# A change to a kernel

A Trainium2 kernel in Tile. Each change is traced through the code before it is run; then its result is given, and at the end why.

## The inputs

From the reference program:

~~~python
D_MODEL = 1024
BATCH = 1
SEQ = 256
DEPTH = 4
DEC_BATCH = 1
DEC_SEQ = 64
PAST_LEN = 256
CHUNK = 64
N_MIXERS = 3
N_RET = (DEPTH + 2) // 3
N_POOL = (DEPTH + 1) // 3
N_ATT = DEPTH // 3
D_FF = 2816
EPS = 1e-6
RET_HEADS = 4
RET_DK = D_MODEL // RET_HEADS
RET_DV = 2 * D_MODEL // RET_HEADS
ROPE_BASE = 10000.0
POOL_WINDOWS = (2, 4, 8, 16)
POOL_GROUPS = 4
POOL_GC = D_MODEL // POOL_GROUPS
POOL_BUF = 15
ATT_HEADS = 16
ATT_HD = D_MODEL // ATT_HEADS
LEFT_CHUNKS = 8
BAND_ROWS = LEFT_CHUNKS * CHUNK
REL_MIN = -(CHUNK - 1)
REL_MAX = 256
REL_SIZE = REL_MAX - REL_MIN + 1
NEG_INF = -1e30
kernel_name = 'hybrid_streaming_encoder_step'
F32 = jnp.float32
_drawn_inputs = setup_inputs
def setup_inputs(seed: int = 0) -> dict:
    key = jax.random.key(seed)
    ks = jax.random.split(key, 26)
    def nrm(k, shape, scale):
        return jax.random.normal(k, shape, F32) * scale
    wc = min(BAND_ROWS, PAST_LEN)
    d = D_MODEL
    return {
        'x_prompt': nrm(ks[0], (BATCH, SEQ, d), 1.0),
        'x_sample': nrm(ks[1], (DEC_BATCH, DEC_SEQ, d), 1.0),
        'c_prompt': nrm(ks[2], (BATCH, d), 1.0),
        'c_sample': nrm(ks[3], (DEC_BATCH, d), 1.0),
        'state_ret': nrm(ks[4], (N_RET, DEC_BATCH, RET_HEADS, RET_DK, RET_DV), 0.5),
        'state_pool': nrm(ks[5], (N_POOL, DEC_BATCH, POOL_BUF, d), 1.0),
        'cache_att_k': nrm(ks[6], (N_ATT, DEC_BATCH, wc, ATT_HEADS, ATT_HD), 1.0),
        'cache_att_v': nrm(ks[7], (N_ATT, DEC_BATCH, wc, ATT_HEADS, ATT_HD), 1.0),
        'norm_g': 1.0 + nrm(ks[8], (DEPTH, 3, d), 0.02),
        'ada_w': nrm(ks[9], (DEPTH, d, 9 * d), 0.5 * d ** -0.5),
        'ada_b': nrm(ks[10], (DEPTH, 9 * d), 0.02),
        'ffn1_w_in': nrm(ks[11], (DEPTH, d, 2 * D_FF), d ** -0.5),
        'ffn1_w_out': nrm(ks[12], (DEPTH, D_FF, d), D_FF ** -0.5),
        'ffn2_w_in': nrm(ks[13], (DEPTH, d, 2 * D_FF), d ** -0.5),
        'ffn2_w_out': nrm(ks[14], (DEPTH, D_FF, d), D_FF ** -0.5),
        'ret_w_in': nrm(ks[15], (N_RET, d, 6 * d), d ** -0.5),
        'ret_w_out': nrm(ks[16], (N_RET, 2 * d, d), (2 * d) ** -0.5),
        'ret_gn_g': 1.0 + nrm(ks[17], (N_RET, RET_HEADS, RET_DV), 0.02),
        'pool_w': nrm(ks[18], (N_POOL, POOL_GROUPS, POOL_GC, POOL_GC), POOL_GC ** -0.5),
        'pool_b': nrm(ks[19], (N_POOL, d), 0.02),
        'pool_scale': 1.0 + nrm(ks[20], (N_POOL, d), 0.02),
        'att_w_qkv': nrm(ks[21], (N_ATT, d, 3 * d), d ** -0.5),
        'att_w_o': nrm(ks[22], (N_ATT, d, d), d ** -0.5),
        'att_q_g': 1.0 + nrm(ks[23], (N_ATT, ATT_HD), 0.02),
        'att_k_g': 1.0 + nrm(ks[24], (N_ATT, ATT_HD), 0.02),
        'att_rel_bias': nrm(ks[25], (N_ATT, ATT_HEADS, REL_SIZE), 0.5),
    }
def setup_inputs(seed=0):
    import zlib
    import numpy as np
    out = dict(_drawn_inputs(seed))
    spreads = {}
    factors = {'cache_att_k': 2.8, 'ret_gn_g': 8.0, 'pool_b': 4.746, 'pool_scale': 8.0, 'att_q_g': 8.0}
    for name, (base, spread) in spreads.items():
        noise = np.random.default_rng([zlib.crc32(name.encode()), seed]).standard_normal(out[name].shape)
        drawn = base * np.exp(spread * noise) if base else spread * noise
        out[name] = __import__('jax').numpy.asarray(drawn.astype(out[name].dtype))
    for name, factor in factors.items():
        out[name] = (out[name] * factor).astype(out[name].dtype)
    return out
~~~

## The kernel

This version passes the check below. Parts that the changes do not touch are left out, as marked.

~~~python
import heapq
from collections import deque
from contextlib import ExitStack
import numpy as np
import concourse.bass as bass
import concourse.tile as tile
from concourse import mybir
from concourse._compat import with_exitstack
F32 = mybir.dt.float32
F32R = mybir.dt.float32r
I32 = mybir.dt.int32
AF = mybir.ActivationFunctionType
ALU = mybir.AluOpType
AX = mybir.AxisListType
PSUM = bass.MemoryType.PSUM
P = 128
D = 1024
KT = D // P
NP_, NS = 256, 64
NT = NP_ + NS
SEQS = ((0, NP_), (NP_, NT))
TOKT = ((0, 128), (128, 256), (256, 320))
NB = NT + 2
NPOOL = NB + 16
DEPTH = 4
DFF = 2816
FT = DFF // P
EPS = 1e-6
RH, RDK, RDV = 4, 256, 512
WINDOWS = (2, 4, 8, 16)
NBUF = 15
NPAIR = 8
HD = 64
REL_MIN, REL_MAX = -63, 256
NEG = -1e30
GAMMA = [1.0 - 2.0 ** (-5.0 - h) for h in range(RH)]
SUBS = []
for _i in range(DEPTH):
    SUBS += [("ffn1", _i), (("ret", "pool", "att")[_i % 3], _i), ("ffn2", _i)]
PE_STEP=1
ROOM_IN = {"ffn": 0.4, "ret": 0.1, "poo": 0.0, "att": 0.0}
# ... lines 42 to 47 stand in the diff
    out = []
    if kind in ("ffn1", "ffn2"):
        wi, wo = kind + "_w_in", kind + "_w_out"
        for m in range(FT):
            for kt in range(KT):
                out.append((wi, layer, kt, m * P))
                out.append((wi, layer, kt, DFF + m * P))
        for m in range(KT):
            for kt in range(FT):
                out.append((wo, layer, kt, m * P))
    elif kind == "ret":
        for h in range(RH):
            for base, n, w in ((0, 2, RDK), (D, 2, RDK), (2 * D, 4, RDV), (4 * D, 4, RDV)):
                for m in range(n):
                    for kt in range(KT):
                        out.append(("ret_w_in", j, kt, base + h * w + m * P))
        out += [("ret_w_out", j, kt, m * P) for m, kt in out_order(4 * RH, 12)]
    elif kind == "pool":
        for g in range(4):
            for kt in range(2):
                for m in range(2):
                    out.append(("pool_w", (j, g), kt, m * P))
    else:
        for hp, part in att_columns():
            for base in ((0, D), (2 * D,))[part]:
                for kt in range(KT):
                    out.append(("att_w_qkv", j, kt, base + hp * P))
        out += [("att_w_o", j, kt, m * P) for m, kt in out_order(NPAIR, 6)]
    return out
def out_order(nk, early):
    out = [(m, kt) for kts in (range(early), range(early, nk)) for m in range(4) for kt in kts]
    return out + [(m, kt) for m in range(4, KT) for kt in range(nk)]
def att_columns():
    late = (NPAIR - 3, NPAIR - 2, NPAIR - 1)
    out = []
    for hp in range(NPAIR):
        out += [(hp, 0)] if hp in late else [(hp, 0), (hp, 1)]
    return out + [(hp, 1) for hp in late]
def chunk_starts(subs):
    starts, n = [], 0
    for kind, layer in subs:
        starts.append(n)
        n += len(sub_tiles(kind, layer)) // 8
    return starts, n
def ada_plan(subs):
    starts, total = chunk_starts(subs)
    due, room = {}, [0.0] * total
    for n, (kind, layer) in enumerate(subs):
# ... lines 96 to 108 left out
    for v in order:
        if got[due[v] - 2] >= done + KT:
            for t in range(KT):
                done += 1
                c = max(1, int(np.searchsorted(got, done - 1e-6)) - 1)
                plan.setdefault(c, []).append(("d", v, t))
        else:
            on_pe.append(v)
    at = 1.0
    for i, v in enumerate(on_pe):
        rest = min((due[u] - 2 - at) / (KT / PE_STEP * (k + 1)) for k, u in enumerate(on_pe[i:]))
        for kt in range(0, KT, PE_STEP):
            plan.setdefault(int(at), []).append(("a", v, kt))
            at += max(0.0, rest)
    return plan
def ada_layout(subs):
    return {v: what for todo in ada_plan(subs).values() for what, v, _ in todo} | {0: "a", 1: "a"}
class Consts:
    def __init__(self):
        self.at, self.parts, self.n = {}, [], 0
    def add(self, name, a):
        a = np.asarray(a, np.float32).reshape(P, -1)
        self.at[name] = (self.n, self.n + a.shape[1])
        self.parts.append(a)
        self.n += a.shape[1]
def constants():
    c = Consts()
    c.add("ident", np.eye(P))
# ... lines 137 to 139 left out
    c.add("blk", blk)
    c.add("ones", np.ones((P, 1)))
    own = (np.arange(P) >= NP_ - NPOOL + P) & (np.arange(P) < NT - NPOOL + P)
    c.add("own", own)
    c.add("rest", ~own)
    return c
def tables():
    c = Consts()
    half = RDK // 2
    inv = np.float32(10000.0) ** (-np.arange(half, dtype=np.float32) / np.float32(half))
    ang = np.arange(NT, dtype=np.float32)[None, :] * inv.astype(np.float32)[:, None]
    c.add("cos", np.cos(ang.astype(np.float64)))
    c.add("sin", np.sin(ang.astype(np.float64)))
# ... lines 153 to 156 left out
    c.add("dec", dec)
    kd = np.stack([g[:, :, 0] ** (255 - np.arange(P)[:, None]), g[:, :, 0] ** (127 - np.arange(P)[:, None]),
                   g[:, :, 0] ** np.maximum(63 - np.arange(P)[:, None], 0)], axis=2) / 16.0
    c.add("kdec", kd)
    c.add("qdec", np.broadcast_to(g ** (np.arange(NS) + 1.0)[None, None, :], (P, RH, NS)))
    return c
def windows():
    out = np.zeros((P, 4, 448))
    for g, w in enumerate(WINDOWS):
# ... lines 166 to 170 left out
        for i in range(NS):
            c = 384 + i
            for p in range(i - w + 1, i + 1):
                row = first + NP_ + p if p >= 0 else first + NB + NBUF + p
# ... lines 175 to 177 left out
CONSTS, TABLES = constants(), tables()
class Stream:
    def __init__(self, k, subs):
        self.k, self.nc = k, k.nc
        self.plan = ada_plan(subs)
        _, self.total = chunk_starts(subs)
# ... lines 184 to 186 left out
        for n in range(self.total):
            todo = self.plan.get(n, [])
            if n + AHEAD < self.total:
                self.units.append(("m", n + AHEAD))
# ... lines 191 to 196 left out
        for _ in range(NRAW):
            self.load()
    def load(self):
# ... lines 200 to 203 left out
        t = self.k.raw.tile([P, 1024], F32, tag="raw", name="raw")
        src = self.k.wmain[u[1]] if u[0] == "m" else self.k.wada[u[1], u[2]]
        self.nc.sync.dma_start(out=t, in_=src)
        self.loaded.append((u, t))
# ... lines 208 to 211 left out
    def split_hi(self, c):
        if c < self.total:
            t = self.take(("m", c))
            hi = self.k.split.tile([P, 1024], F32R, tag="hi", name="hi")
            self.nc.scalar.activation(out=hi, in_=t, func=AF.Copy)
            self.split_t[c] = [hi, t]
    def split_lo(self, c):
        if c < self.total:
            hi, t = self.split_t[c]
            lo = self.k.split.tile([P, 1024], F32R, tag="lo", name="lo")
            self.nc.vector.tensor_tensor(out=lo, in0=t, in1=hi.bitcast(F32), op=ALU.subtract)
            self.load()
            self.split_t[c][1] = lo
    def next_tile(self):
        return self.next_tiles(1)
    def next_tiles(self, n):
# ... lines 228 to 242 left out
        hi, lo = self.split_t[self.chunk]
        s = slice(self.pos * P, (self.pos + n) * P)
        self.pos += n
        return hi[:, s], lo[:, s]
class Kernel:
    def __init__(self, ctx, tc, a, subs):
        self.tc, self.nc, self.a = tc, tc.nc, a
        self.subs = subs
# ... lines 251 to 264 stand in the diff
            t = one.tile(shape, F32, tag=name, name=name)
            self.nc.sync.dma_start(out=t, in_=a[name])
            return t
        nc = self.nc
        self.ct = load("ct", [P, KT, 2])
        self.x = load("xt", [P, KT, NT])
# ... lines 271 to 275 left out
        def load_late():
            tab = load("tab", [P, TABLES.n])
            self.vecs = load("vecs", [P, 52])
            def const(name, *dims):
                lo, hi = TABLES.at[name]
                ap = tab[:, lo:hi]
# ... lines 282 to 284 left out
            self.qdec = const("qdec", RH, NS)
# ... lines 286 to 288 left out
        self.xh = one.tile([P, KT, NPOOL], F32R, tag="xh", name="xh")
        self.xl = one.tile([P, KT, NPOOL], F32R, tag="xl", name="xl")
        self.rx = one.tile([P, NPOOL], F32, tag="rx", name="rx")
        self.acc = one.tile([P, 384], F32, tag="acc", name="acc")
        self.cpad = one.tile([P, KT, 32], F32, tag="cpad", name="cpad")
        nc.vector.memset(self.rx, 1.0)
        nc.vector.memset(self.acc, 0.0)
        nc.vector.memset(self.cpad, 0.0)
        self.modv = {}
        self.ada_ps = None
    def mm3(self, out, hi, lo, xh, xl, start, stop):
        t = self.nc.tensor
# ... lines 301 to 319 stand in the diff
        v = self.nc.vector
        y = self.small.tile([P, n], F32, tag=f"y{n}", name="y")
        hm = self.small.tile([P, n], F32, tag=f"hm{n}", name="hm")
        t = self.small.tile([P, n], F32, tag=f"nt{n}", name="nt")
        v.tensor_scalar(out=y.bitcast(I32), in0=m.bitcast(I32), scalar1=-0.5, scalar2=1597463007.0,
                        op0=ALU.mult, op1=ALU.add)
        v.tensor_scalar(out=hm, in0=m, scalar1=-0.5, scalar2=None, op0=ALU.mult)
        for _ in range(3):
            v.tensor_tensor(out=t, in0=y, in1=hm, op=ALU.mult)
            v.tensor_tensor(out=t, in0=t, in1=y, op=ALU.mult)
            v.scalar_tensor_tensor(out=y, in0=t, scalar=1.5, in1=y, op0=ALU.add, op1=ALU.mult)
        return y
    def at(self, delay, f):
        self.queued += 1
        heapq.heappush(self.queue, (self.now + delay, self.queued, f))
    def after_norm(self, delay, f):
        self.at(max(delay, self.rx_at - self.now), f)
# ... lines 337 to 343 left out
    def ada_pe(self, v, kts):
        nc = self.nc
        for kt in kts:
# ... lines 347 to 353 left out
        if kts[-1] == KT - 1:
            tr = self.small.tile([P, KT, 32], F32, tag="adat", name="adat", bufs=1)
# ... lines 356 to 358 left out
    def ada_dve(self, v, i):
# ... lines 360 to 363 left out
        for s in range(2):
            nc.vector.scalar_tensor_tensor(out=self.junk, in0=t, scalar=1.0, in1=self.cb[:, s], op0=ALU.mult,
                                           op1=ALU.mult, accum_out=self.modv[v][:, i, s:s + 1])
# ... lines 367 to 369 left out
    def ada_end(self, v, o, src):
# ... lines 371 to 373 left out
        tt.tensor_tensor(out=o, in0=src, in1=self.ada_b[:, v].to_broadcast(dims), op=ALU.add)
        kind = self.subs[n][0]
        if what == 1:
            tt.scalar_tensor_tensor(out=o, in0=o, scalar=1.0, in1=self.norm_g[:, n].to_broadcast(dims),
                                    op0=ALU.add, op1=ALU.mult)
        elif what == 2 and kind in ("ffn1", "ffn2"):
            tt.tensor_scalar(out=o, in0=o, scalar1=0.5, scalar2=None, op0=ALU.mult)
        self.modv[v] = o
    def operand_hi(self, n, t):
        g = self.modv[3 * n + 1]
        for s, (b, e) in enumerate(SEQS):
            self.nc.scalar.activation(out=self.xh[:, t, b:e], in_=self.x[:, t, b:e], func=AF.Copy,
                                      scale=g[:, t, s:s + 1])
    def operand_lo(self, n, t):
        g = self.modv[3 * n + 1]
        for s, (b, e) in enumerate(SEQS):
            self.nc.vector.scalar_tensor_tensor(
# ... lines 391 to 397 stand in the diff
        if t:
            self.nc.vector.tensor_tensor(out=self.acc[:, 0:NT], in0=self.acc[:, 0:NT], in1=sq[:, 0:NT], op=ALU.add)
    def shift_columns(self, n):
        nc = self.nc
        b = self.modv[3 * n]
        nc.scalar.activation(out=self.xh[:, :, NT:NB], in_=b, func=AF.Copy)
        nc.vector.tensor_tensor(out=self.xl[:, :, NT:NB], in0=b, in1=self.xh[:, :, NT:NB].bitcast(F32), op=ALU.subtract)
    def rstd(self, cols):
        ps = self.wk.tile([P, 512], F32, tag="wk", name="stat")
        for k, (b, e) in enumerate(cols):
            self.nc.tensor.matmul(out=ps[:, k:k + 1], lhsT=self.acc[:, b:e], rhs=self.ones, start=True, stop=True)
        m = self.small.tile([P, 3], F32, tag="m3", name="m3")
        self.nc.vector.tensor_scalar(out=m, in0=ps[:, 0:3], scalar1=1.0 / D, scalar2=EPS, op0=ALU.mult, op1=ALU.add)
        return self.rsqrt(m, 3)
    def begin(self):
        nc = self.nc
        st = {}
        def stat():
            st["y"] = self.rstd(tuple((P * k, P * k + P) for k in range(3)))
        def spread():
            y = st["y"]
            ps = self.wk.tile([P, 512], F32, tag="wk", name="rps")
            for k, (b, e) in enumerate(TOKT):
                nc.tensor.matmul(out=ps[:, b:e], lhsT=y[:, k:k + 1].to_broadcast([P, P]), rhs=self.ident[:, 0:e - b],
                                 start=True, stop=True)
            nc.vector.tensor_copy(out=self.rx[:, 0:NT], in_=ps[:, 0:NT])
        self.at(5, stat)
        self.at(8, spread)
        self.rx_at = self.now + 8
    def residual(self, n, m, ps, gain=None):
        nc = self.nc
        self.finish_operand()
        g = self.modv[3 * n + 2] if gain is None else gain
        for s, (b, e) in enumerate(SEQS):
            nc.vector.scalar_tensor_tensor(out=self.x[:, m, b:e], in0=ps[:, b:e], scalar=g[:, m, s:s + 1],
                                           in1=self.x[:, m, b:e], op0=ALU.mult, op1=ALU.add)
        self.after_residual(n, m)
    def after_residual(self, n, m):
# ... lines 436 to 439 left out
        sq = self.square(m)
        def rest():
            self.operand_lo(n + 1, m)
            self.add_square(m, sq)
        self.unfinished = rest
        if m == KT - 1:
            self.finish_operand()
        else:
            self.at(1, self.finish_operand)
    def finish_operand(self):
        f, self.unfinished = self.unfinished, None
        if f is not None:
            f()
    def project(self, ps, ncol=NB):
# ... lines 454 to 491 stand in the diff
                    if n + 1 < len(self.subs):
                        self.shift_columns(n + 1)
# ... lines 494 to 500 stand in the diff
        with self.tc.tile_pool(name=f"ret{n}", bufs=2) as rp:
            y1 = [None] * (4 * RH)
            self.begin()
            for h in range(RH):
                self.retention_head(rp, j, h, y1)
            self.out_projection(n, 4 * RH, 12, y1)
    def retention_head(self, rp, j, h, y1):
        nc, a = self.nc, self.a
        q, k, v, g, o, on = [], [], [], [], [], []
# ... lines 510 to 526 stand in the diff
            v_(out=r0, in0=r0, in1=r1, op=ALU.subtract)
            v_(out=z0, in0=z0, in1=self.sin, op=ALU.mult)
            v_(out=z1, in0=z1, in1=self.cos, op=ALU.mult)
            v_(out=r1, in0=z0, in1=z1, op=ALU.add)
            z[:] = [r0, r1]
        def halves(t):
            return ((0, P, 0),) if t < 2 else ((0, NS, 0), (0, NS, NS))
        def k_rows(ts):
            ps = wk()
            for i, t in enumerate(ts):
# ... lines 537 to 540 left out
            for i, t in enumerate(ts):
                for b, e, o in halves(t):
                    nc.scalar.activation(out=kd[o:o + e, t, :], in_=ps[b:e, 256 * i:256 * i + 256], func=AF.Copy,
                                         scale=self.kdec[b:e, h, t:t + 1])
        def v_rows(t):
            b, e = TOKT[t]
            ps = wk()
            for i in range(4):
                nc.tensor.transpose(out=ps[0:e - b, P * i:P * i + P], in_=v[i][:, b:e], identity=self.ident)
            for b, e, o in halves(t):
                nc.scalar.activation(out=vt[o:o + e, t, :], in_=ps[b:e, :], func=AF.Copy)
        def scores():
            ps = wk()
            for out, kb, ke, qb, qe in ((ps[:, 0:256], 0, 128, 0, 256), (ps[:, 256:384], 128, 256, 128, 256),
                                        (ps[0:NS, 384:448], 256, 320, 256, 320)):
                for d in range(2):
                    nc.tensor.matmul(out=out, lhsT=k[d][:, kb:ke], rhs=q[d][:, qb:qe], start=d == 0, stop=d == 1)
            nc.vector.tensor_tensor(out=sd[:, 0:256], in0=ps[:, 0:256], in1=self.dec[:, h, :], op=ALU.mult)
            nc.vector.tensor_tensor(out=sd[:, 256:384], in0=ps[:, 256:384], in1=self.dec[:, h, 0:128], op=ALU.mult)
            nc.vector.tensor_tensor(out=sd[0:NS, 384:448], in0=ps[0:NS, 384:448], in1=self.dec[0:NS, h, 0:NS],
                                    op=ALU.mult)
            for d in range(2):
                nc.vector.tensor_tensor(out=qd[:, d], in0=q[d][:, NP_:NT], in1=self.qdec[:, h, :], op=ALU.mult)
        def attend(t):
# ... lines 565 to 567 left out
            ps = wk()
            pairs = (((sd[:, 0:128], vt[:, 0]),), ((sd[:, 128:256], vt[:, 0]), (sd[:, 256:384], vt[:, 1])),
                     ((qd[:, 0], s0[:, 0]), (qd[:, 1], s0[:, 1]), (sd[0:NS, 384:448], vt[0:NS, 2])))[t]
            for i, (w, x) in enumerate(pairs):
                nc.tensor.matmul(out=ps[0:r, :], lhsT=w, rhs=x, start=i == 0, stop=i == len(pairs) - 1)
            o.append(ps)
            st = self.small.tile([P, 6], F32, tag="bn", name="bn")
            nc.vector.bn_stats(out=st[0:r], in_=ps[0:r, :])
            nc.vector.bn_aggr(out=mv[0:r, t, :], in_=st[0:r])
        def group_norm():
            m = self.small.tile([P, 3], F32, tag="gnm", name="gnm")
            nc.vector.tensor_scalar(out=m, in0=mv[:, :, 1], scalar1=EPS, scalar2=None, op0=ALU.add)
            y = self.rsqrt(m, 3)
            nb = self.small.tile([P, 3], F32, tag="gnb", name="gnb")
            nc.vector.scalar_tensor_tensor(out=nb, in0=mv[:, :, 0], scalar=-1.0, in1=y, op0=ALU.mult, op1=ALU.mult)
            for t, (b, e) in enumerate(TOKT):
                r = e - b
                u = rp.tile([P, RDV], F32, tag="on", name="on", bufs=3)
                nc.scalar.activation(out=u[0:r], in_=o[t][0:r, :], func=AF.Identity, scale=y[0:r, t:t + 1],
                                     bias=nb[0:r, t:t + 1])
                on.append(u)
        def gate(i):
            ps = wk()
            for t, (b, e) in enumerate(TOKT):
# ... lines 592 to 598 stand in the diff
        def state_prompt(d):
# ... lines 600 to 606 stand in the diff
            ps = [wk(), wk()]
            for d in range(2):
# ... lines 609 to 621 stand in the diff
            nonlocal s0
            s0 = rp.tile([P, 2, RDV], F32, tag="s0", name="s0", bufs=1)
# ... lines 624 to 637 stand in the diff
        self.at(9, group_norm)
        last = h == RH - 1
        for i in range(4):
            self.at(13 + (1 if last else 2) * i, lambda i=i: gate(i))
# ... lines 642 to 649 stand in the diff
            hi, lo = self.stream.next_tile()
            if i == 0 and n + 1 < len(self.subs):
                self.shift_columns(n + 1)
# ... lines 653 to 661 stand in the diff
        nc, a = self.nc, self.a
        v = nc.vector
        cols = ((0, P), (P, 2 * P), (NPOOL - P, NPOOL))
        with self.tc.tile_pool(name=f"pool{n}", bufs=1) as pp:
            def one(name, shape):
                return pp.tile(shape, F32, tag=name, name=name)
            g, b = self.modv[3 * n + 1], self.modv[3 * n]
# ... lines 669 to 672 left out
            nc.scalar.activation(out=self.xh[:, :, NB:NPOOL], in_=buf, func=AF.Copy)
            v.tensor_tensor(out=self.xl[:, :, NB:NPOOL], in0=buf, in1=self.xh[:, :, NB:NPOOL].bitcast(F32),
                            op=ALU.subtract)
            gain, add = one("gain", [P, KT, 2]), one("add", [P, KT, 2])
            rows = one("rows", [P, KT, 2, NBUF])
            for s, (_, e) in enumerate(SEQS):
                v.tensor_tensor(out=gain[:, :, s], in0=self.modv[3 * n + 2][:, :, s], in1=self.vecs[:, 40:48],
                                op=ALU.mult)
                v.tensor_tensor(out=add[:, :, s], in0=gain[:, :, s], in1=self.vecs[:, 32:40], op=ALU.mult)
                nc.scalar.activation(out=rows[:, :, s], in_=self.x[:, :, e - NBUF:e], func=AF.Copy)
            u = [one(f"u{t}", [P, D]) for t in range(3)]
# ... lines 684 to 691 stand in the diff
                        c = 4 * q + 2 * i + kt
                        for t, (c0, c1) in enumerate(cols):
                            self.mm3(ps[t, q][:, 256 * i:256 * i + 256], self.xh[:, c, c0:c1], self.xl[:, c, c0:c1],
                                     hi, lo, kt == 0, kt == 1)
                if q == 0:
                    y = self.rstd(cols)
                    v.tensor_tensor(out=y[:, 2:3], in0=y[:, 2:3], in1=self.own, op=ALU.mult)
                    v.tensor_tensor(out=y[:, 2:3], in0=y[:, 2:3], in1=self.rest, op=ALU.add)
                    for m in range(KT):
                        for s, (c0, c1) in enumerate(SEQS):
                            nc.gpsimd.tensor_scalar(out=self.x[:, m, c0:c1], in0=self.x[:, m, c0:c1],
                                                    scalar1=add[:, m, s:s + 1], scalar2=None, op0=ALU.add)
            if n + 1 < len(self.subs):
                self.shift_columns(n + 1)
            for t in range(3):
                nc.scalar.activation(out=u[t][:, 0:512], in_=ps[t, 0], func=AF.Copy, scale=y[:, t:t + 1])
# ... lines 708 to 714 stand in the diff
                self.residual(n, m, po, gain)
            rp = self.wk.tile([P, 512], F32, tag="wk", name="rps")
            for t, (c0, c1) in enumerate(TOKT):
                o = c0 - cols[t][0]
                nc.tensor.matmul(out=rp[:, c0:c1], lhsT=y[:, t:t + 1].to_broadcast([P, P]),
                                 rhs=self.ident[:, o:o + c1 - c0], start=True, stop=True)
            full = [P, KT, NBUF]
            for s, (_, e) in enumerate(SEQS):
                r = rows[:, :, s]
                v.tensor_tensor(out=r, in0=r, in1=rp[:, None, e - NBUF:e].to_broadcast(full), op=ALU.mult)
                v.tensor_tensor(out=r, in0=r, in1=g[:, :, s:s + 1].to_broadcast(full), op=ALU.mult)
                v.tensor_tensor(out=r, in0=r, in1=b[:, :, s:s + 1].to_broadcast(full), op=ALU.add)
            nc.gpsimd.dma_start(out=a["pool_o"], in_=rows)
    def attention(self, n, layer):
        nc, a = self.nc, self.a
        with self.tc.tile_pool(name=f"att{n}", bufs=2) as ap:
            o1 = [None] * NPAIR
            self.begin()
            pairs = [self.attention_pair(ap, hp, o1) for hp in range(NPAIR)]
            for hp, part in att_columns():
                pairs[hp][part]()
            self.out_projection(n, NPAIR, 6, o1)
    def attention_pair(self, ap, hp, o1):
        nc, a = self.nc, self.a
        ts = nc.vector.tensor_scalar
        fb, fs, ck, cv, vt, pr, pt = (None,) * 7
        z = {}
        def start():
            nonlocal fb, fs, ck, cv, vt, pr, pt
            fb = ap.tile([P, 2, 384], F32, tag="fb", name="fb")
            nc.gpsimd.dma_start(out=fb, in_=a["fb"][:, hp])
            nc.gpsimd.memset(fb[0:64, :, 320:384], NEG)
            fs = ap.tile([P, NT], F32, tag="fs", name="fs")
# ... lines 748 to 769 stand in the diff
                for t, (b, e) in enumerate(TOKT):
                    c = 6 * i + 2 * t
                    for o in ((0,) if e - b == P else (0, 64)):
                        nc.tensor.matmul(out=ps[o:o + e - b, c:c + 2], lhsT=z[s][:, b:e], rhs=self.blk,
                                         start=True, stop=True)
            m = self.small.tile([P, 12], F32, tag="m12", name="m12")
            ts(out=m, in0=ps[:, 0:12], scalar1=1.0 / HD, scalar2=EPS, op0=ALU.mult, op1=ALU.add)
            y = z["y"] = self.rsqrt(m, 12)
            rq = z["rq"] = self.small.tile([P, 6], F32, tag="rq", name="rq")
            ts(out=rq, in0=y[:, 0:6], scalar1=HD ** -0.5, scalar2=None, op0=ALU.mult)
        def v_rows():
            ps = wk()
            for t, (b, e) in enumerate(TOKT):
                nc.tensor.transpose(out=ps[0:e - b, P * t:P * t + P], in_=z["v"][:, b:e], identity=self.ident)
            nc.scalar.activation(out=vt[:, 0:2].rearrange("p a b -> p (a b)"), in_=ps[:, 0:256], func=AF.Copy)
            nc.scalar.activation(out=vt[0:NS, 2], in_=ps[0:NS, 256:384], func=AF.Copy)
        def keys():
            ps = wk()
            for t, (b, e) in enumerate(TOKT):
                r = e - b
                w = z["y"][0:r, 6 + 2 * t:8 + 2 * t]
# ... lines 791 to 797 stand in the diff
            nc.gpsimd.dma_start(out=a["k_o"][hp], in_=kn)
            z["kq"] = kq
            ts(out=ck, in0=ck, scalar1=self.vecs[:, 48:49], scalar2=None, op0=ALU.mult)
        def softmax(parts):
            n = len(parts)
            nm = self.small.tile([P, n], F32, tag=f"nm{n}", name="nm")
            sm = self.small.tile([P, n], F32, tag=f"sm{n}", name="sm")
            for i, p in enumerate(parts):
                nc.vector.tensor_reduce(out=nm[:, i:i + 1], in_=p, axis=AX.X, op=ALU.max, negate=True)
                nc.scalar.activation(out=p, in_=p, func=AF.Exp, bias=nm[:, i:i + 1], accum_out=sm[:, i:i + 1])
            nc.vector.reciprocal(out=sm, in_=sm)
            for i, p in enumerate(parts):
                ts(out=p, in0=p, scalar1=sm[:, i:i + 1], scalar2=None, op0=ALU.mult)
        def scored(out, ps, rq, bias):
            nc.vector.scalar_tensor_tensor(out=out, in0=ps, scalar=rq, in1=bias, op0=ALU.mult, op1=ALU.add)
        def prompt_scores():
            q, k = z["q"], z["kq"]
            parts = []
            for e in range(2):
                ps = wk()
# ... lines 818 to 820 left out
                for t, (b, f) in enumerate(((0, 128), (128, 384))):
                    p = pr[:, 384 * e + b:384 * e + f]
                    scored(p, ps[:, b:f], z["rq"][:, 2 * t + e:2 * t + e + 1], fb[:, e, 384 - (f - b):384])
                    parts.append(p)
            softmax(parts)
        def sample_scores():
            ps = wk()
            q, k = z["q"], z["kq"]
# ... lines 829 to 832 left out
            p = pr[:, 768:1088]
# ... lines 834 to 837 left out
        def turn(e):
            ps = wk()
            src = [pr[:, c:min(c + P, 1088)] for c in range(384 * e, min(384 * e + 384, 1088), P)]
            for i, p in enumerate(src):
                r = p.shape[1]
                nc.tensor.transpose(out=ps[0:r, P * i:P * i + P], in_=p, identity=self.ident)
            if e < 2:
                nc.scalar.activation(out=pt[e], in_=ps[:, 0:384], func=AF.Copy)
            else:
                nc.scalar.activation(out=pt[e][:, 0:256], in_=ps[:, 0:256], func=AF.Copy)
                nc.scalar.activation(out=pt[e][0:NS, 256:384], in_=ps[0:NS, 256:384], func=AF.Copy)
        def values():
            ps = wk()
            for e in range(2):
                r = slice(64 * e, 64 * e + 64)
                s = pt[2].rearrange("p (t x) -> p t x", t=3)[:, :, 64 * e:64 * e + 64]
                for out, pairs in ((ps[r, 0:128], ((vt[:, 0, r], pt[e][:, 0:128]),)),
                                   (ps[r, 128:256], ((vt[:, 0, r], pt[e][:, 128:256]), (vt[:, 1, r], pt[e][:, 256:384]))),
                                   (ps[r, 256:320], ((cv[:, 0, r], s[:, 0]), (cv[:, 1, r], s[:, 1]),
                                                     (vt[0:NS, 2, r], s[0:NS, 2])))):
# ... lines 858 to 876 stand in the diff
    k = Kernel(ctx, tc, a, subs)
    nc = k.nc
    k.stream = Stream(k, subs)
    nc.scalar.activation(out=k.cpad[:, :, 0:2], in_=k.ct, func=AF.Silu)
    for t in range(KT):
        k.add_square(t, k.square(t))
# ... lines 883 to 896 left out
    nc.scalar.activation(out=k.cb, in_=k.cb, func=AF.Silu)
    for n, (kind, layer) in enumerate(subs):
# ... lines 899 to 907 left out
def kernel_body(ctx, tc, a, subs=SUBS):
    with tc.manual_schedule():
        build(ctx, tc, a, subs)
def feature_major(v, n):
    return np.ascontiguousarray(np.asarray(v).reshape(n, KT, P).transpose(2, 0, 1))
def lay_out(inputs, subs=SUBS):
    i = {k: np.asarray(v) for k, v in inputs.items()}
    f = np.float32
    tiles = [t for kind, layer in subs for t in sub_tiles(kind, layer)]
    wmain = np.empty((len(tiles) // 8, P, 8, P), f)
    for n, (w, j, kt, col) in enumerate(tiles):
# ... lines 919 to 934 left out
    fs = fb[0:NS, :, 0:NT].reshape(NS, NPAIR, 2, NT)
# ... lines 936 to 942 left out
    return {
# ... lines 944 to 952 left out
        "s0": i["state_ret"][:, 0].reshape(2, RH, 2, P, RDV).transpose(0, 1, 3, 2, 4),
        "win": windows(),
        "buf": np.concatenate([i["state_pool"][0, 0], np.zeros((1, D), f)]).reshape(16, KT, P).transpose(2, 1, 0),
        "ckt": i["cache_att_k"][0, 0].reshape(NP_, NPAIR, P).transpose(2, 1, 0),
        "cv": i["cache_att_v"][0, 0].reshape(2, P, D).transpose(1, 0, 2),
        "fb": fb.reshape(P, NPAIR, 2, 384),
        "fs": fs.transpose(2, 0, 1, 3).reshape(P, NPAIR, NT),
    }
OUTS = {
    "yt": (P, KT, NT),
    "ret_p": (2, RH, 2, P, RDV),
    "ret_s": (2, RH, 2, P, RDV),
    "pool_o": (P, KT, 2, NBUF),
    "k_o": (NPAIR, P, NT),
    "v_o": (NPAIR, P, NT),
}
def kernel(**inputs):
# ... lines 970 to 973 left out
    for name, v in lay_out(inputs).items():
        v = np.ascontiguousarray(v, dtype=np.float32)
        arrays[f"in_{name}"] = v
        a[name] = nc.dram_tensor(f"in_{name}", v.shape, F32, kind="ExternalInput").ap()
    for name, shape in OUTS.items():
        a[name] = nc.dram_tensor(f"out_{name}", shape, F32, kind="ExternalOutput").ap()
# ... lines 980 to 985 left out
    vo = got["v_o"].transpose(2, 0, 1).reshape(NT, 16, HD)
    pool = got["pool_o"].transpose(2, 3, 1, 0).reshape(2, NBUF, D)
    c = np.ascontiguousarray
    return (c(y[None, :NP_]), c(y[None, NP_:]),
            got["ret_p"].reshape(2, 1, RH, RDK, RDV), got["ret_s"].reshape(2, 1, RH, RDK, RDV),
            c(pool[None, 0:1]), c(pool[None, 1:2]),
            c(ko[None, None, :NP_]), c(vo[None, None, :NP_]), c(ko[None, None, NP_:]), c(vo[None, None, NP_:]))
~~~

## The check

Each version is built for the chip and then run in the instruction-level simulator with its race detector on. The run must end, and the outputs must be finite and agree with the reference within bounds. A version can fail by a data race, a semaphore race, a deadlock, NaN or inf, wrong values, a read of memory that it has not written, or a refusal by the build. The simulator fills memory that was never written with NaN and refuses most reads of bytes that still belong to an earlier tile. Tile gives a tile its slot at its first write; tiles of one tag take their slots in the order in which the code first writes them, while other ready work may be reordered; a deadlock over slots is found when the kernel is built.

## Change 1, to the kernel above

~~~diff
--- before.py
+++ after.py
@@ -42,6 +42,7 @@
 ROOM_OUT = {"ffn": 0.6, "ret": 0.4, "poo": 0.0, "att": 0.3}
 AHEAD = 3
 NRAW = 6
+NTWIN, NWIDE = 24, 2
 NSPLIT = AHEAD + 1
 def sub_tiles(kind, layer):
     j = layer // 3
@@ -251,14 +252,15 @@
         self.wmain, self.wada = a["wmain"], a["wada"]
         self.now, self.queued, self.queue = 0, 0, []
         self.rx_at = 0
-        self.unfinished = None
+        self.unfinished, self.half = None, None
         one = self.one = ctx.enter_context(tc.tile_pool(name="one", bufs=1))
         self.raw = ctx.enter_context(tc.tile_pool(name="raw", bufs=NRAW))
         self.split = ctx.enter_context(tc.tile_pool(name="split", bufs=NSPLIT))
         self.mod = ctx.enter_context(tc.tile_pool(name="mod", bufs=4))
         self.small = ctx.enter_context(tc.tile_pool(name="small", bufs=2))
-        self.wide = ctx.enter_context(tc.tile_pool(name="wide", bufs=48))
-        self.mm = ctx.enter_context(tc.tile_pool(name="mm", bufs=4, space=PSUM))
+        self.twin = ctx.enter_context(tc.tile_pool(name="twin", bufs=NTWIN))
+        self.wide = ctx.enter_context(tc.tile_pool(name="wide", bufs=NWIDE))
+        self.mm = ctx.enter_context(tc.tile_pool(name="mm", bufs=2, space=PSUM))
         self.wk = ctx.enter_context(tc.tile_pool(name="wk", bufs=3, space=PSUM))
         self.adap = ctx.enter_context(tc.tile_pool(name="adap", bufs=1, space=PSUM))
         def load(name, shape):
@@ -301,19 +303,32 @@
         t.matmul(out=out, lhsT=hi, rhs=xh, start=start, stop=False)
         t.matmul(out=out, lhsT=hi, rhs=xl, start=False, stop=False)
         t.matmul(out=out, lhsT=lo, rhs=xh, start=False, stop=stop)
-    def wide_t(self, name, dt=F32):
-        return self.wide.tile([P, NB], dt, tag="w", name=name)
+    def banks(self):
+        self.half = None
+        return self.mm.tile([P, 2, 512], F32, tag="mm", name="mm")
+    def bank(self):
+        if self.half is None:
+            t = self.banks()
+            self.half = t[:, 1]
+            return t[:, 0]
+        t, self.half = self.half, None
+        return t
+    def twins(self, name, dt=F32, n=2):
+        return self.twin.tile([P, n, NB], dt, tag="twin", name=name)
+    def single(self, name):
+        return self.wide.tile([P, NT], F32, tag="wide", name=name)
     def parts(self, src):
-        hi, lo = self.wide_t("ph", F32R), self.wide_t("pl", F32R)
-        self.nc.scalar.activation(out=hi[:, 0:NT], in_=src, func=AF.Copy)
-        self.nc.vector.tensor_tensor(out=lo[:, 0:NT], in0=src, in1=hi[:, 0:NT].bitcast(F32), op=ALU.subtract)
+        t = self.twins("part", F32R)
+        hi, lo = t[:, 0, 0:NT], t[:, 1, 0:NT]
+        self.nc.scalar.activation(out=hi, in_=src, func=AF.Copy)
+        self.nc.vector.tensor_tensor(out=lo, in0=src, in1=hi.bitcast(F32), op=ALU.subtract)
         return hi, lo
     def parts_later(self, src, done):
-        hi = self.wide_t("ph", F32R)
-        self.nc.scalar.activation(out=hi[:, 0:NT], in_=src, func=AF.Copy)
+        t = self.twins("part", F32R)
+        hi, lo = t[:, 0, 0:NT], t[:, 1, 0:NT]
+        self.nc.scalar.activation(out=hi, in_=src, func=AF.Copy)
         def rest():
-            lo = self.wide_t("pl", F32R)
-            self.nc.vector.tensor_tensor(out=lo[:, 0:NT], in0=src, in1=hi[:, 0:NT].bitcast(F32), op=ALU.subtract)
+            self.nc.vector.tensor_tensor(out=lo, in0=src, in1=hi.bitcast(F32), op=ALU.subtract)
             done((hi, lo))
         self.at(1, rest)
     def rsqrt(self, m, n):
@@ -391,7 +406,7 @@
                 out=self.xl[:, t, b:e], in0=self.x[:, t, b:e], scalar=g[:, t, s:s + 1],
                 in1=self.xh[:, t, b:e].bitcast(F32), op0=ALU.mult, op1=ALU.subtract)
     def square(self, t):
-        sq = self.acc if t == 0 else self.wide_t("sq")
+        sq = self.acc if t == 0 else self.single("sq")
         self.nc.scalar.activation(out=sq[:, 0:NT], in_=self.x[:, t, :], func=AF.Square)
         return sq
     def add_square(self, t, sq):
@@ -454,38 +469,37 @@
         for kt in range(KT):
             hi, lo = self.stream.next_tile()
             self.mm3(ps[:, 0:ncol], hi, lo, self.xh[:, kt, 0:ncol], self.xl[:, kt, 0:ncol], kt == 0, kt == KT - 1)
-    def normed(self, ps, name):
-        t = self.wide_t(name)
-        self.nc.vector.tensor_tensor(out=t, in0=ps[:, 0:NB], in1=self.rx[:, 0:NB], op=ALU.mult)
+    def normed(self, ps):
+        n = ps.shape[1]
+        t = self.twins("twin", n=n)
+        self.nc.vector.tensor_tensor(out=t, in0=ps[:, :, 0:NB],
+                                     in1=self.rx[:, None, 0:NB].to_broadcast([P, n, NB]), op=ALU.mult)
+        return [t[:, i] for i in range(n)]
+    def shifted(self, t, func=AF.Identity):
+        for s, (b, e) in enumerate(SEQS):
+            self.nc.scalar.activation(out=t[:, b:e], in_=t[:, b:e], func=func, bias=t[:, NT + s:NT + s + 1])
         return t
-    def shifted(self, t, func=AF.Identity, out=None):
-        out = t if out is None else out
-        for s, (b, e) in enumerate(SEQS):
-            self.nc.scalar.activation(out=out[:, b:e], in_=t[:, b:e], func=func, bias=t[:, NT + s:NT + s + 1])
-        return out
     def ffn(self, n):
         nc = self.nc
         hid = []
-        def evac(pg, pu):
-            tg, tu = self.normed(pg, "tg"), self.normed(pu, "tu")
-            self.shifted(tg, AF.Silu)
-            self.at(1, lambda: combine(tg, tu))
-        def combine(tg, tu):
-            for s, (b, e) in enumerate(SEQS):
-                nc.vector.scalar_tensor_tensor(out=tu[:, b:e], in0=tu[:, b:e], scalar=tu[:, NT + s:NT + s + 1],
-                                               in1=tg[:, b:e], op0=ALU.add, op1=ALU.mult)
-            self.parts_later(tu[:, 0:NT], hid.append)
+        def evac(ps):
+            g, u = self.normed(ps)
+            self.shifted(g, AF.Silu)
+            self.shifted(u)
+            self.at(1, lambda: combine(g[:, 0:NT], u[:, 0:NT]))
+        def combine(g, u):
+            nc.vector.tensor_tensor(out=u, in0=u, in1=g, op=ALU.mult)
+            self.parts_later(u, hid.append)
         self.begin()
         for m in range(FT):
-            pg = self.mm.tile([P, 512], F32, tag="mm", name="pg")
-            pu = self.mm.tile([P, 512], F32, tag="mm", name="pu")
+            ps = self.banks()
             for kt in range(KT):
-                for ps in (pg, pu):
+                for i in range(2):
                     hi, lo = self.stream.next_tile()
-                    self.mm3(ps[:, 0:NB], hi, lo, self.xh[:, kt, 0:NB], self.xl[:, kt, 0:NB], kt == 0, kt == KT - 1)
-            self.after_norm(1, lambda pg=pg, pu=pu: evac(pg, pu))
+                    self.mm3(ps[:, i, 0:NB], hi, lo, self.xh[:, kt, 0:NB], self.xl[:, kt, 0:NB], kt == 0, kt == KT - 1)
+            self.after_norm(1, lambda ps=ps: evac(ps))
         for m in range(KT):
-            po = self.mm.tile([P, 512], F32, tag="mm", name="po")
+            po = self.bank()
             for kt in range(FT):
                 hi, lo = self.stream.next_tile()
                 if m == 0 and kt == 0:
@@ -494,7 +508,7 @@
                 if kt >= len(hid):
                     self.flush()
                 h, l = hid[kt]
-                self.mm3(po[:, 0:NT], hi, lo, h[:, 0:NT], l[:, 0:NT], kt == 0, kt == FT - 1)
+                self.mm3(po[:, 0:NT], hi, lo, h, l, kt == 0, kt == FT - 1)
             self.residual(n, m, po)
     def retention(self, n, layer):
         nc, a, j = self.nc, self.a, layer // 3
@@ -510,17 +524,18 @@
         vt = rp.tile([P, 3, RDV], F32, tag="vt", name="vt", bufs=1)
         kd = rp.tile([P, 3, RDK], F32, tag="kd", name="kd", bufs=1)
         sd = rp.tile([P, 448], F32, tag="sd", name="sd", bufs=1)
-        qd = rp.tile([P, 2, NS], F32, tag="qd", name="qd")
+        qd = rp.tile([P, 2, NS], F32, tag="qd", name="qd", bufs=1)
         mv = self.small.tile([P, 3, 2], F32, tag="mv", name="mv")
         def wk():
             return self.wk.tile([P, 512], F32, tag="wk", name="wk")
         def linear(ps, dst):
-            dst.append(self.shifted(self.normed(ps, "lin")))
+            dst += [self.shifted(t) for t in self.normed(ps)]
         def gated(ps):
-            g.append(self.shifted(self.normed(ps, "gate"), AF.Silu))
+            g.extend(self.shifted(t, AF.Silu) for t in self.normed(ps))
         def rotate(z):
             z0, z1 = (t[:, 0:NT] for t in z)
-            r0, r1 = self.wide_t("r0")[:, 0:NT], self.wide_t("r1")[:, 0:NT]
+            r = self.twins("rot")
+            r0, r1 = r[:, 0, 0:NT], r[:, 1, 0:NT]
             v_ = nc.vector.tensor_tensor
             v_(out=r0, in0=z0, in1=self.cos, op=ALU.mult)
             v_(out=r1, in0=z1, in1=self.sin, op=ALU.mult)
@@ -592,7 +607,7 @@
                 nc.tensor.transpose(out=ps[:, b:e], in_=on[t][0:e - b, P * i:P * i + P],
                                     identity=self.ident[0:e - b, 0:e - b])
             c = 16 * j + 4 * h + i
-            y = self.wide_t("y")[:, 0:NT]
+            y = self.single("y")
             nc.vector.scalar_tensor_tensor(out=y, in0=ps[:, 0:NT], scalar=self.vecs[:, c:c + 1], in1=g[i][:, 0:NT],
                                            op0=ALU.mult, op1=ALU.mult)
             y1[4 * h + i] = self.parts(y)
@@ -600,7 +615,7 @@
             ps = wk()
             for t in range(2):
                 nc.tensor.matmul(out=ps, lhsT=kd[:, t, P * d:P * d + P], rhs=vt[:, t], start=t == 0, stop=t == 1)
-            st = rp.tile([P, RDV], F32, tag="st", name="st", bufs=4)
+            st = rp.tile([P, RDV], F32, tag="st", name="st", bufs=3)
             nc.scalar.activation(out=st, in_=ps, func=AF.Copy)
             nc.gpsimd.dma_start(out=a["ret_p"][j, h, d], in_=st)
         def state_sample():
@@ -609,13 +624,14 @@
                 r = slice(NS * d, NS * d + NS)
                 nc.tensor.matmul(out=ps[d], lhsT=kd[r, 2, P * d:P * d + P], rhs=vt[r, 2], start=True, stop=True)
             for d in range(2):
-                st = rp.tile([P, RDV], F32, tag="st", name="st", bufs=4)
+                st = rp.tile([P, RDV], F32, tag="st", name="st", bufs=3)
                 nc.vector.scalar_tensor_tensor(out=st, in0=s0[:, d], scalar=float(GAMMA[h] ** 64), in1=ps[d],
                                                op0=ALU.mult, op1=ALU.add)
                 nc.gpsimd.dma_start(out=a["ret_s"][j, h, d], in_=st)
-        def column(f):
-            ps = self.mm.tile([P, 512], F32, tag="mm", name="pr")
-            self.project(ps)
+        def columns(f):
+            ps = self.banks()
+            for i in range(2):
+                self.project(ps[:, i])
             self.after_norm(1, lambda: f(ps))
         s0 = None
         def load_state():
@@ -624,14 +640,13 @@
             nc.gpsimd.dma_start(out=s0, in_=a["s0"][j, h])
         self.at(12, load_state)
         for z in (q, k):
-            for _ in range(2):
-                column(lambda ps, z=z: linear(ps, z))
+            columns(lambda ps, z=z: linear(ps, z))
             self.after_norm(1, lambda z=z: rotate(z))
         self.at(7, lambda: k_rows((0, 1)))
         self.at(8, scores)
         self.at(9, lambda: k_rows((2,)))
-        for _ in range(4):
-            column(lambda ps: linear(ps, v))
+        for _ in range(2):
+            columns(lambda ps: linear(ps, v))
         for t in range(3):
             self.at(4 + t, lambda t=t: v_rows(t))
             self.at(7 + t, lambda t=t: attend(t))
@@ -642,8 +657,8 @@
         for d in range(2):
             self.at(18 + d if last else 14 + 2 * d, lambda d=d: state_prompt(d))
         self.at(20, state_sample)
-        for _ in range(4):
-            column(gated)
+        for _ in range(2):
+            columns(gated)
     def out_projection(self, n, nk, early, operands):
         ps = {}
         for i, (m, kt) in enumerate(out_order(nk, early)):
@@ -653,9 +668,9 @@
             if operands[kt] is None:
                 self.flush()
             if kt == 0:
-                ps[m] = self.mm.tile([P, 512], F32, tag="mm", name="po")
+                ps[m] = self.bank()
             h, l = operands[kt]
-            self.mm3(ps[m][:, 0:NT], hi, lo, h[:, 0:NT], l[:, 0:NT], kt == 0, kt == nk - 1)
+            self.mm3(ps[m][:, 0:NT], hi, lo, h, l, kt == 0, kt == nk - 1)
             if kt == nk - 1:
                 self.residual(n, m, ps[m])
     def pooling(self, n, layer):
@@ -684,8 +699,7 @@
             ps = {}
             for q in range(2):
                 for t in range(3):
-                    pool, tag = (self.wk, "wk") if q == 1 and t else (self.mm, "mm")
-                    ps[t, q] = pool.tile([P, 512], F32, tag=tag, name="pm")
+                    ps[t, q] = (self.wk.tile([P, 512], F32, tag="wk", name="pm") if q == 1 and t else self.bank())
                 for i in range(2):
                     for kt in range(2):
                         hi, lo = self.stream.next_tiles(2)
@@ -708,7 +722,7 @@
             for t in range(3):
                 v.tensor_scalar(out=u[t][:, 512:D], in0=ps[t, 1], scalar1=y[:, t:t + 1], scalar2=None, op0=ALU.mult)
             for m in range(KT):
-                po = self.mm.tile([P, 512], F32, tag="mm", name="po")
+                po = self.bank()
                 for t, (w0, w1, b0, b1) in enumerate(((0, 256, 0, 256), (256, 384, 128, 256), (384, 448, 256, 320))):
                     nc.tensor.matmul(out=po[:, b0:b1], lhsT=u[t][:, P * m:P * m + P], rhs=win[:, m // 2, w0:w1],
                                      start=t != 1, stop=t != 0)
@@ -748,22 +762,24 @@
             nc.gpsimd.dma_start(out=fs, in_=a["fs"][:, hp])
             ck = ap.tile([P, NP_], F32, tag="ck", name="ck")
             nc.gpsimd.dma_start(out=ck, in_=a["ckt"][:, hp])
-            cv = ap.tile([P, 2, P], F32, tag="cv", name="cv", bufs=3)
-            nc.gpsimd.dma_start(out=cv, in_=a["cv"][:, :, P * hp:P * hp + P])
             vt = ap.tile([P, 3, P], F32, tag="vt", name="vt")
             pr = ap.tile([P, 1088], F32, tag="pr", name="pr")
             pt = [ap.tile([P, 384], F32, tag=f"pt{e}", name="pt", bufs=1) for e in range(3)]
+        def old_values():
+            nonlocal cv
+            cv = ap.tile([P, 2, P], F32, tag="cv", name="cv")
+            nc.gpsimd.dma_start(out=cv, in_=a["cv"][:, :, P * hp:P * hp + P])
         def wk():
             return self.wk.tile([P, 512], F32, tag="wk", name="wk")
-        def linear(ps, name):
-            t = self.shifted(self.normed(ps, name))
-            z[name] = t[:, 0:NT]
-            if name == "v":
-                nc.gpsimd.dma_start(out=a["v_o"][hp], in_=t[:, 0:NT])
-            else:
-                sq = self.wide_t("sq")
-                nc.scalar.activation(out=sq[:, 0:NT], in_=t[:, 0:NT], func=AF.Square)
-                z[name + "2"] = sq
+        def linear(ps, names):
+            sq = self.twins("sq") if names == "qk" else None
+            for i, (t, name) in enumerate(zip(self.normed(ps), names)):
+                z[name] = self.shifted(t)[:, 0:NT]
+                if name == "v":
+                    nc.gpsimd.dma_start(out=a["v_o"][hp], in_=z[name])
+                else:
+                    z[name + "2"] = sq[:, i]
+                    nc.scalar.activation(out=z[name + "2"][:, 0:NT], in_=z[name], func=AF.Square)
         def stats():
             ps = wk()
             for i, s in enumerate(("q2", "k2")):
@@ -791,7 +807,8 @@
                 for i in range(2):
                     nc.tensor.matmul(out=ps[64 * i:64 * i + 64, b:e], lhsT=w[:, i:i + 1].to_broadcast([r, 64]),
                                      rhs=self.ident[0:r, 0:r], start=True, stop=True)
-            kn, kq = self.wide_t("kn")[:, 0:NT], self.wide_t("kq")[:, 0:NT]
+            t = self.twins("keys")
+            kn, kq = t[:, 0, 0:NT], t[:, 1, 0:NT]
             nc.vector.scalar_tensor_tensor(out=kn, in0=z["k"], scalar=self.vecs[:, 49:50], in1=ps[:, 0:NT],
                                            op0=ALU.mult, op1=ALU.mult)
             ts(out=kq, in0=kn, scalar1=self.vecs[:, 48:49], scalar2=None, op0=ALU.mult)
@@ -858,19 +875,19 @@
                     for i, (w, x) in enumerate(pairs):
                         nc.tensor.matmul(out=out, lhsT=w, rhs=x, start=i == 0, stop=i == len(pairs) - 1)
             o1[hp] = self.parts(ps[:, 0:NT])
-        def column(name):
-            ps = self.mm.tile([P, 512], F32, tag="mm", name="pr")
-            self.project(ps)
-            self.after_norm(1, lambda: linear(ps, name))
+        def columns(names):
+            ps = self.banks()[:, 0:len(names)]
+            for i in range(len(names)):
+                self.project(ps[:, i])
+            self.after_norm(1, lambda: linear(ps, names))
         def first():
             start()
-            column("q")
-            column("k")
-            for delay, f in ((4, stats), (7, keys), (9, prompt_scores), (10, sample_scores), (13, lambda: turn(0)),
+            columns("qk")
+            for delay, f in ((4, stats), (7, keys), (9, prompt_scores), (10, sample_scores), (11, old_values), (13, lambda: turn(0)),
                              (14, lambda: turn(1)), (15, lambda: turn(2)), (17, values)):
                 self.at(delay, f)
         def second():
-            column("v")
+            columns("v")
             self.at(5, v_rows)
         return first, second
 def build(ctx, tc, a, subs=SUBS):
~~~

### Trace

**Step 1. The diff, hunk by hunk.**
- `NTWIN, NWIDE = 24, 2` are added.
- Pools: `wide` with 48 slots of [P,322] becomes `twin` (24 of [P,2,322]) and `wide` (2 of [P,320]). `mm` goes from 4 one-bank slots to 2 slots.
- `banks()` hands out [P,2,512]; `bank()` hands out its halves. `parts` and `parts_later` take one twin.
- `square` uses `single`. `normed` covers n banks in one instruction. `shifted` loses `out`.
- FFN: one bank pair per m; `combine` now multiplies after a shift of `u`. `po` comes from `bank()`.
- Retention: `qd` goes to bufs 1, `st` to 3; linear, gated and rotate use twins, `y` a single, and `columns` replaces `column`.
- Out projection and pooling take `bank()`.
- Attention: `cv` moves to `old_values` with bufs 2; `linear` takes names, `keys` a twin, and `columns("qk")` and `columns("v")` replace three columns.

**Step 2. Operands of `normed`.** `in0=ps[:, :, 0:NB]` is [P,n,322] in PSUM and `in1` is `rx` broadcast with step 0 from SBUF. That is one PSUM input, which the PSUM page of the Trainium skill allows for VectorE. Each matmul still writes `ps[:, i, 0:NB]`, 1288 bytes inside one 2 KiB bank. The operands are legal.

**Step 3. Accumulation groups in a pair.** `self.half = t[:, 1]` is another bank, and the zero region of a start matmul is one bank, so interleaving i = 0, 1 in the FFN clears nothing foreign. PSUM stays at 2·2 + 3 + 1 = 8 banks.

**Step 4. FFN values.** Before: (tu + shift)·silu. Now `self.shifted(u)` adds the shift over each of `SEQS`, then `combine` multiplies by `g`. The value is the same. `hid` entries are slices of NT columns and are used whole. Right.

**Step 5. Twin slots, FFN.** 22 parts live to the end, and at most two evacuation twins overlap them: 22 + 2 = 24. Before, it was 44 + 4 = 48. It fits exactly.

**Step 6. Twin slots elsewhere.** Retention: 12 parts of earlier heads, two of `g`, and q and k with their rotations give 18. Later there are 16 parts and two of `g`. Attention: 8 parts plus a few of qk, sq, keys and v stays under 24. An n = 1 twin shares slots sized to the maximum. No shortage.

**Step 7. `wide` with two slots.** `residual` calls `finish_operand` first, so one `sq` is pending at most. `y` in `gate` is read at once by `parts(y)`. Two suffice.

**Step 8. Space.** With 32-byte padding, 48·1312 = 62976 becomes 24·2592 + 2·1280 = 64768, growth 1792. Retention returns 512 + 2048, attention 1024. Several `one` tiles are in left-out lines, so the total cannot be formed. Some doubt remains, though the peak section changes by only about 0.5 KiB: retention 30464 + 62976 = 93440 before, attention 29184 + 64768 = 93952 after.

**Step 9. What is the unit of `now`?** The incrementing lines are left out, but the passing code bounds it. Let a column of 8 weight tiles last c ticks.
- In passing retention, `mm` has 4 slots, and the fifth column needs the evacuation of the first, which `after_norm` holds until `rx_at = now + 8`. So 4c ≥ 8, c ≥ 2.
- In attention, pair 5 runs qk, then qk of 6 and 7 (four columns), then its v. `v_rows` comes 5 later and must precede `values` at 17 after qk. So 5c + 5 ≤ 17, c ≤ 2.4.

So c is 2, half a chunk per tick.

**Step 10. `mm` slots in FFN and retention at the start.** FFN: m = 0 ends at tick 4, m = 1 at 8, and m = 2 needs a slot from tick 8, when `evac` of m = 0 becomes due. Retention: q ends at 4, k at 8, the first v pair starts at 8. Both match the old four-bank reach.

**Step 11. `mm` slots in attention at the start.** Order from `att_columns()`: (0,0), (0,1), (1,0).
- `columns("qk")` of pair 0 takes slot A, ticks 0 to 4.
- `columns("v")` runs `self.banks()[:, 0:len(names)]`: it takes all of slot B, though it fills one bank, ticks 4 to 6.
- `columns("qk")` of pair 1 calls `banks()` at tick 6 and needs A or B again.

Has either been evacuated? Both went through `self.after_norm(1, ...)`, with delay `max(delay, self.rx_at - self.now)`, so neither `linear` is emitted before tick 8. Before the change, q0, k0, v0 and q1 filled four banks and the fifth column began at tick 8, just in time. Now the third allocation is at tick 6, after three columns. Even c = 2.4 gives 7.2, still below 8.

**Step 12. Can the evacuation run anyway?** `linear` calls `normed`, which reads `self.rx`. That is written by `spread`, queued by `self.at(8, spread)`, whose `rps` matmuls are on TensorE. In code order they come after the matmuls of pair 1's qk. The TensorE page has matmuls in program order. So the qk matmul of pair 1 waits for the slot, the slot waits for `normed`, `normed` waits for `rx`, and `rx` waits for matmuls queued behind the waiting one. The cycle is closed. The kernel is built under `tc.manual_schedule()`, and the bound in step 9 shows that its timing relies on code order. Which of A or B is released makes no difference.

**Step 13. Does `half` help?** `banks()` sets `self.half = None` and always takes a new slot, and the last FFN pair is already evacuated by its `residual` calls. Nothing gives a third slot.

**Step 14. The moved `cv`.** It is loaded at 11 after qk and read at 17. With pair spacing 6 (late pairs 4), the load two pairs later comes at 11 + 8 = 19 at the earliest, after 17. `nonlocal cv` binds it for `values`. Two buffers suffice.

**Step 15. `st` and `qd`.** Each `st` has a DMA that drains it and waits on nothing later. `qd` of one head is read by `attend(2)` well before the next head's `scores`. Both close.

**Step 16. Weighing.** The numerics, twin counts and bank contents hold. The fault is the first attention section: a lone v column occupies a two-bank slot, so only three columns fit before normalisation instead of four, and the fourth needs an evacuation that depends on later TensorE work. The build should find this slot cycle before anything runs. A space refusal is the smaller alternative. The forecast is a deadlock.

Verdict before the run: it deadlocks (chance of passing: 13 in 100).

### Result

The version deadlocked.

~~~text
DeadlockException: Deadlock detected!
Tile mm_16134 (needed by I-16143, InstMatmult from kernel.py::303) is waiting for a slot of tag 'mm' (without tag= or offset=, a tile's tag is its name) of pool 'mm' (bufs=2); all of that tag's slots are held by mm_16010, mm_16071.
Tile raw_16203 (needed by I-16204, InstDMACopy from kernel.py::207) is waiting for a slot of tag 'raw' (without tag= or offset=, a tile's tag is its name) of pool 'raw' (bufs=6); all of that tag's slots are held by raw_15910, raw_15972, raw_16027, raw_16057, raw_16108, raw_16141.
If the tiles on a line above must be live at the same time, raise bufs= for their tag or give some of them another tag.
  line 997, in kernel: with tile.TileContext(nc) as tc:
~~~

## Trying a fix

Steps 11 and 12 found it. `mm_16010` is pair 0's `columns("qk")`, `mm_16071` its lone `columns("v")`. `mm_16134`, pair 1's `qk`, needs a slot for `I-16143` at tick 6, ahead of `spread`; `raw_16203` waits behind it. The third tile must come at tick 8, so two full `qk` pairs go first.

~~~diff
--- before.py
+++ after.py
@@ -84,4 +84,5 @@
     for hp in range(NPAIR):
         out += [(hp, 0)] if hp in late else [(hp, 0), (hp, 1)]
+    out[1], out[2] = out[2], out[1]
     return out + [(hp, 1) for hp in late]
 def chunk_starts(subs):
~~~

`qk` of pairs 0 and 1 fill ticks 0 to 8; v0 then takes its slot at tick 8, as the third FFN pair does. `sub_tiles` uses the same list, so weights stay matched. v0 ends at 10, `v_rows` comes at 15 and `values` at 21. Pair 1 follows at spacing 4, already used by the late pairs. The space total, about 0.5 KiB above the old peak, and a fault that the deadlock hid remain the risks. Chance of passing: 85 in 100.

The patched version passed the check.

The run confirms that the new column order breaks the slot cycle and that the space total fits; the patched version was not run on a chip. The patch cures the fault and gives up only the early place of pair 0's v. "The third tile must come at tick 8" is too narrow: tick 8 or later would do. The tick numbers rest on left-out clock lines.

## Why change 1 failed

The rule follows from the code and the message: under `tc.manual_schedule()`, a slot must be released by work that does not stand behind its next taker in TensorE order. Here the release needs `spread`, which `begin` queues at delay 8, so the slots have to hold every column taken before that tick. Before the change the four single banks of `mm` did so: a lone v cost one bank, and the fifth column came only when the first evacuation was due.

On a chip. The build stops while the instructions are being ordered, so no program exists and nothing reaches a chip.

The trace in hindsight. The forecast was right, and by the real cause. Step 11 decided it.

Step 12 is false in one detail: "they come after the matmuls of pair 1's qk". That qk begins at tick 6, and the clock ticks before a column's first and fifth tile, so `spread` at 8 falls inside its first column, that is after 4 tiles or 12 matmuls. The cycle still closes, since the first of those matmuls is the one that waits.

Step 9 infers two ticks per column around left-out lines; the message and the repair fit it. The pass of the patched version also settles the space doubt of step 8 and shows that the slot counts of steps 5 to 7, 14 and 15 suffice.

To carry over. When single PSUM banks are merged into larger slots, count for each section how many columns fit before the first evacuation becomes due, charging a lone column for its whole slot. Check that the evacuation depends on no TensorE work ordered after the next slot's first matmul.
